# Adaptive-norm hybrid block of gated mixing, mLSTM and stick-breaking attention

A Trainium2 kernel in Tile, and a series of changes to it. Each change is traced through the code, then its result is given.

The kernel walks the 16 sequence tiles in blocks of 5, 5 and 6. Per block it normalises and modulates `x`, transposes it into `hT`, and projects it on the TensorEngine with weights split into high and low parts. For each of three head pairs, `c_evac` fills `Qst` and `Kst` and queues the value tiles that `values` puts into `Vst`, and `interleave` alternates the attention generator `stick` with filler generators that project the other branches into DRAM scratch such as `qkT_d` and `gate_d`; `bv_proj` fills `vb_d` after the three pairs. After the blocks, a second phase reloads that scratch, runs the mLSTM recurrence chunk by chunk and weaves it with the output projection. Semaphores come from tracked data dependencies; tiles of one tag share `bufs` slots, taken in the order of their first writes in the code, and `tc.issue_after` adds a few further order edges.

## The inputs

The reference program's inputs, by name, type and shape:

~~~text
x: float32 [1, 2048, 1024]
c: float32 [1, 1024]
norm_g: float32 [1, 1024]
w_ada: float32 [1, 1024, 3072]
b_ada: float32 [1, 3072]
w_in: float32 [1, 1024, 4232]
ga_v_norm: float32 [1, 4, 64]
ga_ws: float32 [1, 4, 128, 128]
ga_bs: float32 [1, 4, 128]
mb_conv_w: float32 [1, 4, 768]
mb_conv_b: float32 [1, 768]
mb_b_i: float32 [1, 4]
mb_b_f: float32 [1, 4]
mb_h_norm: float32 [1, 4, 96]
sc_q_norm: float32 [1, 64]
sc_k_norm: float32 [1, 64]
w_out: float32 [1, 1024, 1024]
~~~

## The kernel

This version passes the check below. Parts that the changes do not touch are left out, as marked.

~~~python
from contextlib import ExitStack, contextmanager
import concourse.bass as bass
import concourse.tile as tile
from concourse import mybir
from concourse.masks import make_identity
from concourse._compat import with_exitstack
F32 = mybir.dt.float32
F32R = mybir.dt.float32r
BF16 = mybir.dt.bfloat16
AF = mybir.ActivationFunctionType
ALU = mybir.AluOpType
AX = mybir.AxisListType
PSUM = bass.MemoryType.PSUM
DRAM = bass.MemoryType.DRAM
P = 128
SEQ = 2048
NT = SEQ // P
D = 1024
KT = D // P
EPS = 1e-6
BLOCKS = [5, 5, 6]
WMAX = 392
STK = -30
T5 = 6
BB = 6
OFF = dict(au=0, av=256, az=512, bq=768, bk=1152, bv=1536, bo=1920, bz=2304, bi=2688,
           cq=2696, ck=3080, cv=3464, cz=3848)
@with_exitstack
def hybrid_block_kernel(ctx: ExitStack, tc: tile.TileContext, x, c, norm_g, w_ada, b_ada, w_in,
# ... lines 30 to 32 left out
    NBMAX = max(BLOCKS)
    HIGH = [-300]
    const = ctx.enter_context(tc.tile_pool(name="const", bufs=1))
    dram = ctx.enter_context(tc.tile_pool(name="scratch", bufs=1, space=DRAM))
    qkT_d = dram.tile([768, SEQ], F32, name="qkT_d")
    vb_d = dram.tile([SEQ, 4 * 97], F32, name="vb_d")
    gate_d = dram.tile([SEQ, 768], F32, name="gate_d")
    y_d = dram.tile([SEQ, 640], F32, name="y_d")
    ga_d = dram.tile([1, D], F32, name="ga_d")
    yb_d = dram.tile([P, 384], F32, name="yb_d")
    c_d = dram.tile([96, 4 * 97], F32, name="c_d")
    m_d = dram.tile([1, 64 * P], F32, name="m_d")
    k_d = [dram.tile([P, 2, SEQ], F32, name=f"k_d{p}") for p in range(3)]
    v_d = [dram.tile([P, NT, 2, P], F32, name=f"v_d{p}") for p in range(3)]
    vl_d = dram.tile([3 * NT, P], F32, name="vl_d")
    ident = const.tile([P, P], F32, name="ident")
    make_identity(nc, ident)
    fold = const.tile([P, 64], F32, name="fold")
    nc.vector.tensor_tensor(fold, ident[:, 0:64], ident[:, 64:128], ALU.add)
    neghalf = const.tile([P, 16], F32, name="neghalf")
    nc.gpsimd.memset(neghalf, -0.5)
    ones_sq = const.tile([P, P], F32, name="ones_sq")
    nc.vector.memset(ones_sq, 1.0)
    ones_row = ones_sq[0:1, :]
    prm = const.tile([P, 36], F32, name="prm")
    wsT = const.tile([P, 4, P], F32, name="wsT")
    vn_bc = const.tile([P, 256], F32, name="vn_bc")
    hn_bc = const.tile([P, 384], F32, name="hn_bc")
    bif_bc = const.tile([P, 2, 4], F32, name="bif_bc")
    c_act = const.tile([P, KT], F32, name="c_act")
    hscale = const.tile([P, D], F32, name="hscale")
    hshift = const.tile([P, D], F32, name="hshift")
    halo = const.tile([P, 6, 3], F32, name="halo")
    nc.gpsimd.memset(halo, 0.0)
    gates = const.tile([P, 2, NT, 4], F32, name="gates")
    vt_end = const.tile([P, 3, P], F32, name="vt_end")
    gT = const.tile([P, 64], F32, name="gT")
    ex = const.tile([P, 3, 64], F32, name="ex")
    decay = const.tile([P, 64], F32, name="decay")
    R_CW, R_CB, R_BS, R_GQ, R_GK = 0, 24, 30, 34, 35
    ps_ctx = ExitStack()
    pj_ctx = ExitStack()
    pproj = pj_ctx.enter_context(tc.tile_pool(name="pproj", bufs=3, space=PSUM, side="right"))
    pz = ps_ctx.enter_context(tc.tile_pool(name="pz", bufs=2, space=PSUM))
    pat = ps_ctx.enter_context(tc.tile_pool(name="pat", bufs=2, space=PSUM))
    pav = ps_ctx.enter_context(tc.tile_pool(name="pav", bufs=1, space=PSUM))
    lw = ExitStack()
    stg_p = lw.enter_context(tc.tile_pool(name="stg", bufs=2))
    wr_p = lw.enter_context(tc.tile_pool(name="wr", bufs=13))
    rs = ExitStack()
    rp = rs.enter_context(tc.tile_pool(name="rp", bufs=1, side="right"))
    stk = rs.enter_context(tc.tile_pool(name="stk", bufs=2, side="right"))
    tmp = rs.enter_context(tc.tile_pool(name="tmp", bufs=2, side="right"))
    Qst = rp.tile([P, NBMAX, 2, 2, P], F32R, name="Qst")
    @contextmanager
    def prio(off):
        p0 = tc.cur_priority
        tc.cur_priority = p0 + off
        yield
        tc.cur_priority = p0 + (tc.cur_priority - p0 - off)
    def flat(t):
        return t.rearrange("p a t -> p (a t)")
    def t512(name):
        return flat(tmp.tile([P, 4, P], F32, tag="t512", bufs=T5, name=name))
    xtiles = {}
    def load_x(i, j, halves=None):
        if halves is None:
            if j % 4 < 2:
                xt = tmp.tile([P, D], F32, tag="xt", name=f"xt{i}")
            else:
                xt = stk.tile([P, D], F32, tag="aT", bufs=3, name=f"xt{i}")
            nc.sync.dma_start(xt, x[0, i * P:(i + 1) * P, :])
            xtiles[i] = [[xt], None]
        else:
            for hh in range(2):
                nc.sync.dma_start(halves[hh], x[0, i * P:(i + 1) * P, hh * 512:(hh + 1) * 512])
            xtiles[i] = [halves, None]
    def rms_x(i):
        parts = xtiles[i][0]
        ssq = tmp.tile([P, 2], F32, tag="ssq", bufs=6, name=f"ssq{i}")
        for n, xp in enumerate(parts):
            junk = tmp.tile([P, D], BF16, tag="t512", bufs=T5, name=f"junk{i}_{n}")
# ... lines 115 to 121 left out
    def x_cols(i, c0, c1):
        parts = xtiles[i][0]
        return parts[0][:, c0:c1] if len(parts) == 1 else parts[c0 // 512][:, c0 % 512:(c1 - 1) % 512 + 1]
    def mod_x(i, c0, c1, eng=None):
        xc = x_cols(i, c0, c1)
        nc.vector.scalar_tensor_tensor(xc, xc, xtiles[i][1], hscale[:, c0:c1], ALU.mult, ALU.mult)
        (eng or nc.gpsimd).tensor_tensor(xc, xc, hshift[:, c0:c1], ALU.add)
    def vg_halves(i):
        return [tmp.tile([P, 2 * NBMAX * 64], F32, tag=tag, bufs=1, name=f"x{i}{tag}")[:, 0:512] for tag in ("va", "gu")]
    def get_x(i, j):
        load_x(i, j % 2)
        rms_x(i)
        for hh in range(len(xtiles[i][0])):
            w = D // len(xtiles[i][0])
            mod_x(i, hh * w, (hh + 1) * w)
    ntag = [0]
    split = {}
    def load_w(src, segs, kp):
        st = stg_p.tile([P, 2, WMAX], F32, tag="st", name=f"st{ntag[0]}_{kp}")
# ... lines 141 to 146 left out
    def weights(src, segs, kps=range(KT // 2), staged=None):
        W = sum(w for _, w in segs)
# ... lines 149 to 151 left out
        for kp in kps:
            if kp * 2 in made:
                for k in (2 * kp, 2 * kp + 1):
                    wt = wr_p.tile([P, 2, WMAX], F32R, tag="wr", name=f"wr{ntag[0]}_{k}")
                    nc.sync.dma_start(wt[:, :, :W].bitcast(F32), made[k])
                    tiles.append(wt)
                continue
            st = staged[kp] if staged else load_w(src, segs, kp)
            for a in range(2):
                wt = wr_p.tile([P, 2, WMAX], F32R, tag="wr", name=f"wr{ntag[0]}_{kp}_{a}")
                nc.scalar.copy(wt[:, 0, :W], st[:, a, :W])
                (nc.vector if a == 0 else nc.gpsimd).tensor_tensor(
                    wt[:, 1, :W], st[:, a, :W], wt[:, 0, :W].bitcast(F32), ALU.subtract)
                made[2 * kp + a] = dram.tile([P, 2, W], F32, name=f"w_d{key}_{2 * kp + a}")
# ... lines 166 to 169 left out
    def c_segs(p):
        segs = [(OFF["cq"] + p * P, P), (OFF["ck"] + p * P, P), (OFF["cv"] + p * P, P)]
        return segs + [(OFF["bi"], 8)] if p == 0 else segs
    ht_p = lw.enter_context(tc.tile_pool(name="ht", bufs=1))
    hT = ht_p.tile([P, 2, KT, NBMAX * P], F32R, name="hT")
    wad_buf = [big[:, hh * 4:hh * 4 + 4, :] for big in
               [rp.tile([P, 8, 512], F32, tag=f"kv{n}", name=f"wad{n}") for n in range(2)] for hh in range(2)]
    rows = tmp.tile([36, P], F32, tag="t512", bufs=T5, name="rows")
    crow = tmp.tile([8, P], F32, tag="t512", bufs=T5, name="crow")
    brow = [stk.tile([P, 512], F32, tag="bb", bufs=BB, name=f"brow{n}") for n in range(4)]
    for n in (2, 0, 3, 1):
        nc.gpsimd.memset(brow[n], 0.0)
    g_bc = [stk.tile([P, 512], F32, tag="bb", bufs=BB, name=f"g_bc{n}") for n in range(2)]
    def ada_load(half):
        for n, c0 in enumerate((1024 + 512 * half, 512 * half)):
            for hh in range(2):
                nc.sync.dma_start(wad_buf[2 * n + hh], w_ada[0, 512 * hh:512 * hh + 512, c0:c0 + 512]
                                  .rearrange("(k p) f -> p k f", p=P))
    def ada(half):
        cs = slice(half * 512, half * 512 + 512)
        for n, c0 in enumerate((1024 + 512 * half, 512 * half)):
            pa = flat(pat.tile([P, 4, P], F32, tag="at", name=f"pada{half}_{n}"))
            acc = brow[c0 // 512]
            w0, w1 = wad_buf[2 * n], wad_buf[2 * n + 1]
            for k in range(6):
                nc.vector.scalar_tensor_tensor(acc, (w0 if k < 4 else w1)[:, k % 4, :], c_act[:, k:k + 1], acc,
                                               ALU.mult, ALU.add)
            for k in (6, 7):
                nc.tensor.matmul(pa, lhsT=c_act[:, k:k + 1].to_broadcast([P, P]), rhs=w1[:, k % 4, :],
                                 start=k == 6, stop=False)
            nc.tensor.matmul(pa, lhsT=ones_sq, rhs=acc, start=False, stop=True)
            if n == 0:
                nc.vector.scalar_tensor_tensor(hscale[:, cs], pa, 1.0, g_bc[half], ALU.add, ALU.mult)
            else:
                nc.scalar.copy(hshift[:, cs], pa)
    nc.sync.dma_start(crow, c.rearrange("o (k p) -> (o k) p", p=P))
# ... lines 206 to 216 left out
    pcr = pat.tile([P, 4, P], F32, tag="at", name="pcr")
    nc.tensor.transpose(pcr[:, 0, 0:8], crow, ident[0:8, 0:8])
    sg0 = tmp.tile([P, KT], F32, tag="sg", bufs=1, name="sg0")
# ... lines 220 to 223 left out
    for j in range(NB0):
        halves = None
        if j == 4:
            halves = vg_halves(4)
# ... lines 228 to 238 left out
    pr = pat.tile([P, 4, P], F32, tag="at", name="pr")
    nc.tensor.transpose(pr[:, 0, 0:36], rows, ident[0:36, 0:36])
    nc.vector.tensor_copy(prm, pr[:, 0, 0:36])
    nc.vector.tensor_scalar(prm[:, R_GQ:R_GQ + 1], prm[:, R_GQ:R_GQ + 1], 0.125, None, ALU.mult)
    for j in (2, 3):
        staged[j] = load_w(w_in[0], c_segs(0), j)
    def hT_half(i, j, hh):
        cols = slice(j * P, (j + 1) * P)
        ks = slice(hh * 4, hh * 4 + 4)
        pt = (pat.tile([P, 4, P], F32, tag="at", name=f"pt{i}_{hh}") if i < BLOCKS[0] else
              pproj.tile([P, 512], F32, tag="proj", name=f"pt{i}_{hh}").rearrange("p (k t) -> p k t", k=4))
# ... lines 250 to 254 left out
    def proj_tc(ps, wt, j, W, ks=range(KT)):
        cols = slice(j * P, (j + 1) * P)
        for k in ks:
            nc.tensor.matmul(ps, lhsT=hT[:, 0, k, cols], rhs=wt[k][:, 0, :W], start=k == 0, stop=False)
            nc.tensor.matmul(ps, lhsT=hT[:, 0, k, cols], rhs=wt[k][:, 1, :W], start=False, stop=False)
            nc.tensor.matmul(ps, lhsT=hT[:, 1, k, cols], rhs=wt[k][:, 0, :W], start=False, stop=k == KT - 1)
            yield 3 * W / 2.4
    def c_proj(b, t0, nb, p):
        segs = c_segs(p)
        W = sum(w for _, w in segs)
        if t0 > 0:
            T0 = t0 * P
            for s0 in range(0, T0, 512):
                s1 = min(s0 + 512, T0)
                nc.sync.dma_start(Kst[:, :, s0:s1].bitcast(F32), k_d[p][:, :, s0:s1])
                nc.sync.dma_start(Vst[:, s0 // P:s1 // P].bitcast(F32), v_d[p][:, s0 // P:s1 // P])
        with prio(HIGH[0]):
            wt = weights(w_in[0], segs)
        for j in range(nb):
            ps = pproj.tile([P, 512], F32, tag="proj", name=f"pc{p}_{t0 + j}")
            yield from proj_tc(ps[:, :W], wt, j, W)
            nxt = c_evac(b, t0, p, j, ps)
            next(nxt)
            if j > 0:
                run(prev)
            prev = nxt
        run(prev)
    late = []
    v_before = {}
    def values(pool_after, act_after):
        b, p, i, dv, vt = late.pop(0)
        with tc.issue_after(pool_after.ins):
            nc.gpsimd.tensor_tensor(dv, dv, vt, ALU.subtract)
        dv2 = dv.rearrange("p (h d) -> p h d", h=2)
        with tc.issue_after(act_after.ins):
            nc.scalar.copy(Vst[:, i, :, 0:64], dv2)
        nc.gpsimd.tensor_tensor(Vst[:, i, :, 64:128], dv2, Vst[:, i, :, 0:64].bitcast(F32), ALU.subtract)
        if b < len(BLOCKS) - 1:
            nc.sync.dma_start(v_d[p][:, i], Vst[:, i].bitcast(F32))
    def c_evac(b, t0, p, j, ps):
# ... lines 295 to 298 left out
        sq = tmp.tile([P, 4, 64], F32, tag="sq", bufs=1, name=f"sq{p}_{i}")
        nc.scalar.activation(sq.rearrange("p a d -> p (a d)"), ps[:, 0:256], AF.Square)
        rr = tmp.tile([P, 4], F32, tag="rr", name=f"rr{p}_{i}")
# ... lines 302 to 304 left out
        dv = tmp.tile([P, P], F32, tag="dv", bufs=4, name=f"dv{p}_{i}")
        if i == 0:
            nc.gpsimd.memset(dv[0:1, :], 0.0)
        else:
            nc.sync.dma_start(dv[0:1, :], v_before[p][P - 1:P, :])
        vt = vt_end[:, p, :] if j == BLOCKS[b] - 1 else tmp.tile([P, P], F32, tag="vt", bufs=4, name=f"vt{p}_{i}")
# ... lines 311 to 313 left out
        v_before[p] = vt
        late.append((b, p, i, dv, vt))
        if j >= 2:
            values(rr_pow, v_copy)
        qk = tmp.tile([P, 4, 2, 64], F32, tag="t512", bufs=T5, name=f"qk{p}_{i}")
        nc.vector.tensor_tensor(qk, ps[:, 0:256].rearrange("p (a d) -> p a d", a=4).unsqueeze(2)
# ... lines 320 to 322 left out
        pt = pat.tile([P, 4, P], F32, tag="at", name=f"pq{p}_{i}")
# ... lines 324 to 335 left out
    def stick(p, t0, nb):
# ... lines 337 to 348 left out
        vlast = {}
        front_act, front_pool = [None], [None]
        def front(u):
            i, j, h, s0, s1 = u
            w = (s1 - s0) * P
            nm = f"{p}_{i}_{h}_{s0}"
            z = pz.tile([P, 512], F32, tag="z", name=f"z{nm}")
            kk = Kst[:, h, s0 * P:s1 * P]
            nc.tensor.matmul(z[:, :w], lhsT=Qst[:, j, 0, h, :], rhs=kk, start=True, stop=False)
            nc.tensor.matmul(z[:, :w], lhsT=Qst[:, j, 1, h, :], rhs=kk, start=False, stop=True)
            bb = stk.tile([P, 512], F32, tag="bb", bufs=BB, name=f"bb{nm}")
            front_act[0] = nc.scalar.activation(bb[:, :w], z[:, :w], AF.Sigmoid, scale=-1.0)
            if s1 == i + 1:
                front_pool[0] = nc.gpsimd.affine_select(out=bb[:, w - P:w], in_=bb[:, w - P:w], pattern=[[-1, P]],
                                        compare_op=ALU.is_gt, fill=1.0, base=0, channel_multiplier=1)
                if h == 0:
                    vlast[i] = stk.tile([P, P], F32, tag="vlast", name=f"vlast{p}_{i}")
# ... lines 366 to 368 left out
            carry[i, h] = bb[:, 0:1]
            st[u] = [bb, None]
            return 2 * w / 2.4
        def middle(u):
# ... lines 373 to 376 left out
            at = pat.tile([P, 4, P], F32, tag="at", name=f"at{nm}")
            for s in range(nb_):
                nc.tensor.transpose(at[:, s, :], bb[:, s * P:(s + 1) * P], ident)
            aT = stk.tile([P, 4, 2, P], F32R, tag="aT", bufs=3, name=f"aT{nm}")
# ... lines 381 to 384 left out
        def back(u):
            i, j, h, s0, s1 = u
            aT = st.pop(u)[1]
            if s1 == i + 1:
                acc[i, h] = pav.tile([P, 4, P], F32, tag="av", name=f"av{p}_{i}_{h}")[:, 0:2, :]
# ... lines 390 to 394 left out
            if s0 == 0:
                t1 = stk.tile([P, P], F32, tag="avs", name=f"avs{p}_{i}_{h}")
                nc.scalar.copy(t1, av[:, 1, :])
                t2 = stk.tile([P, P], F32, tag="avt", name=f"avt{p}_{i}_{h}")
                nc.vector.tensor_tensor(t2, av[:, 0, :], t1, ALU.add)
                outs[i, h] = t2
            return nb_ * 109
        def fin(u):
            i, j, h, s0, s1 = u
            if s0 != 0 or h != 1:
                return 0
            py = flat(pat.tile([P, 4, P], F32, tag="at", name=f"py{p}_{i}"))
            for hh in range(2):
                nc.tensor.matmul(py[:, hh * 64:(hh + 1) * 64], lhsT=outs.pop((i, hh)), rhs=fold, start=True, stop=True)
            yc = stk.tile([P, P], F32, tag="yc", bufs=1, name=f"yc{p}_{i}")
            nc.vector.tensor_tensor(yc, py[:, 0:P], vlast.pop(i), ALU.add)
            nc.sync.dma_start(y_d[i * P:(i + 1) * P, 256 + p * P:256 + (p + 1) * P], yc)
            return 430
        N = len(units)
        for n in range(N + 3):
            for lag, fn in ((0, front), (1, middle), (2, back), (3, fin)):
                if 0 <= n - lag < N:
                    yield fn(units[n - lag])
            if late and n >= 2:
                values(front_pool[0], front_act[0])
    def stick_cost(t0, nb):
        return sum(2 * ((i + 1) * (2 * P / 2.4 + 218) + 215) for i in range(t0, t0 + nb))
    def bqk_proj(t0, nb, half):
        with prio(HIGH[0]):
            wt = weights(w_in[0], [(OFF["bq"] + half * 384, 384)])
        n = nb * P // 2
        for mm in range(3):
            m = half * 3 + mm
            for q in range(2):
                ps = pproj.tile([P, 512], F32, tag="proj", name=f"pb{m}_{t0}_{q}")
                mc = slice(mm * P, (mm + 1) * P)
                tcs = slice(q * n, (q + 1) * n)
                for k in range(KT):
                    nc.tensor.matmul(ps[:, :n], lhsT=wt[k][:, 0, mc], rhs=hT[:, 0, k, tcs], start=k == 0, stop=False)
                    nc.tensor.matmul(ps[:, :n], lhsT=wt[k][:, 0, mc], rhs=hT[:, 1, k, tcs], start=False, stop=False)
                    nc.tensor.matmul(ps[:, :n], lhsT=wt[k][:, 1, mc], rhs=hT[:, 0, k, tcs], start=False,
                                     stop=k == KT - 1)
                    yield 3 * n / 2.4
                xb = tmp.tile([P, 64 * NBMAX + 3], F32, tag="xb", name=f"xb{m}_{t0}_{q}")
                nc.gpsimd.tensor_copy(xb[:, 0:3], halo[:, m, :])
                nc.scalar.copy(xb[:, 3:3 + n], ps[:, :n])
                nc.gpsimd.tensor_copy(halo[:, m, :], xb[:, n:n + 3])
                acc = t512(f"acc{m}_{t0}_{q}")
                nc.scalar.activation(acc[:, :n], ps[:, :n], AF.Identity, scale=prm[:, R_CW + 18 + m:R_CW + 19 + m],
                                     bias=prm[:, R_CB + m:R_CB + m + 1])
                for tap in range(3):
                    cw = prm[:, R_CW + tap * 6 + m:R_CW + tap * 6 + m + 1]
                    nc.vector.scalar_tensor_tensor(acc[:, :n], xb[:, tap:tap + n], cw, acc[:, :n], ALU.mult, ALU.add)
                sg = t512(f"sgc{m}_{t0}_{q}")
                nc.scalar.activation(sg[:, :n], acc[:, :n], AF.Sigmoid)
                nc.vector.scalar_tensor_tensor(acc[:, :n], acc[:, :n], 1.0 if m < 3 else 96.0 ** -0.5, sg[:, :n],
                                               ALU.mult, ALU.mult)
                nc.sync.dma_start(qkT_d[m * P:(m + 1) * P, t0 * P + q * n:t0 * P + (q + 1) * n], acc[:, :n])
    def bv_proj(t0, nb):
        with prio(HIGH[0]):
            wt = weights(w_in[0], [(OFF["bv"], 384)])
        for j in range(nb):
            i = t0 + j
            ps = pproj.tile([P, 512], F32, tag="proj", name=f"pv{i}")
            yield from proj_tc(ps[:, :384], wt, j, 384)
            vb = t512(f"vb{i}")
            vv = vb[:, 0:388].rearrange("p (h e) -> p h e", h=4)
            nc.gpsimd.memset(vv[:, :, 96:97], 1.0)
            nc.scalar.copy(vv[:, :, 0:96], ps[:, :384].rearrange("p (h e) -> p h e", h=4))
            nc.sync.dma_start(vb_d[i * P:(i + 1) * P, :], vb[:, 0:388])
    def bg_proj(t0, nb, half):
        c0 = half * 192
        with prio(HIGH[0]):
            wt = weights(w_in[0], [(OFF["bo"] + c0, 192), (OFF["bz"] + c0, 192)])
        for j in range(nb):
            i = t0 + j
            ps = pproj.tile([P, 512], F32, tag="proj", name=f"pg{half}_{i}")
            yield from proj_tc(ps[:, :384], wt, j, 384)
            sg = t512(f"sgg{half}_{i}")
            nc.scalar.activation(sg[:, 0:384], ps[:, 0:384], AF.Sigmoid)
            g = t512(f"gg{half}_{i}")
            nc.vector.tensor_tensor(g[:, 0:192], ps[:, 192:384], sg[:, 192:384], ALU.mult)
            nc.gpsimd.tensor_tensor(sg[:, 0:192], sg[:, 0:192], hn_bc[:, c0:c0 + 192], ALU.mult)
            nc.gpsimd.tensor_tensor(g[:, 0:192], g[:, 0:192], sg[:, 0:192], ALU.mult)
            nc.sync.dma_start(gate_d[i * P:(i + 1) * P, c0:c0 + 192], g[:, 0:192])
    def cz_proj(t0, nb):
        with prio(HIGH[0]):
            wt = weights(w_in[0], [(OFF["cz"], 384)])
        for j in range(nb):
            i = t0 + j
            ps = pproj.tile([P, 512], F32, tag="proj", name=f"pcz{i}")
            yield from proj_tc(ps[:, :384], wt, j, 384)
            sg = t512(f"sgz{i}")
            nc.scalar.activation(sg[:, 0:384], ps[:, 0:384], AF.Sigmoid)
            nc.vector.tensor_tensor(sg[:, 0:384], ps[:, 0:384], sg[:, 0:384], ALU.mult)
            nc.sync.dma_start(gate_d[i * P:(i + 1) * P, 384:768], sg[:, 0:384])
    def a_proj(t0, nb, p):
        with prio(HIGH[0]):
            wt = weights(w_in[0], [(OFF["au"] + p * P, P), (OFF["av"] + p * P, P), (OFF["az"] + p * P, P)])
        va = tmp.tile([P, 2, NBMAX, 64], F32, tag="va", bufs=1, name=f"va{p}_{t0}")
        gu = tmp.tile([P, 2, NBMAX, 64], F32, tag="gu", bufs=1, name=f"gu{p}_{t0}")
        for j in range(nb):
            i = t0 + j
            ps = pproj.tile([P, 512], F32, tag="proj", name=f"pa{p}_{i}")
            yield from proj_tc(ps[:, :384], wt, j, 384)
            t1 = t512(f"ta{p}_{i}")
            t2 = t512(f"tb{p}_{i}")
            nc.scalar.activation(t1[:, 0:256], ps[:, 0:256], AF.Square)
            nc.vector.tensor_scalar(t1[:, 0:256], t1[:, 0:256], 0.044715, 1.0, ALU.mult, ALU.add)
            nc.vector.tensor_tensor(t1[:, 0:256], ps[:, 0:256], t1[:, 0:256], ALU.mult)
            nc.scalar.activation(t1[:, 0:256], t1[:, 0:256], AF.Sigmoid, scale=1.5957691216057308)
            nc.scalar.activation(t1[:, 256:384], ps[:, 256:384], AF.Sigmoid)
            nc.vector.tensor_tensor(t2[:, 0:384], ps[:, 0:384], t1[:, 0:384], ALU.mult)
            nc.gpsimd.tensor_tensor(gu[:, :, j, :], t2[:, 0:128].rearrange("p (g d) -> p g d", g=2),
                                    t2[:, 256:384].rearrange("p (g d) -> p g d", g=2), ALU.mult)
            nc.scalar.activation(t1[:, 0:128], t2[:, 128:256], AF.Square)
            rr = tmp.tile([P, 2], F32, tag="rra", name=f"rra{p}_{i}")
            nc.vector.tensor_reduce(rr, t1[:, 0:128].rearrange("p (g d) -> p g d", g=2), AX.X, ALU.add)
            nc.gpsimd.tensor_scalar(rr, rr, 1.0 / 64, EPS, ALU.mult, ALU.add)
            nc.gpsimd.tensor_tensor(rr, rr, neghalf[:, 0:2], ALU.pow)
            for g in range(2):
                nc.vector.scalar_tensor_tensor(va[:, g, j, :], t2[:, 128 + g * 64:192 + g * 64], rr[:, g:g + 1],
                                               vn_bc[:, p * P + g * 64:p * P + g * 64 + 64], ALU.mult, ALU.mult)
        for g in range(2):
            n = nb * 64
            psp = flat(pat.tile([P, 4, P], F32, tag="at", name=f"psp{p}_{t0}_{g}"))
            nc.tensor.matmul(psp[:, :n], lhsT=wsT[:, 2 * p + g, :], rhs=va[:, g, 0:nb, :].rearrange("p j d -> p (j d)"),
                             start=True, stop=True)
            bs = prm[:, R_BS + 2 * p + g:R_BS + 2 * p + g + 1]
            gg = gu[:, g, 0:nb, :].rearrange("p j d -> p (j d)")
            nc.vector.scalar_tensor_tensor(gg, psp[:, :n], bs, gg, ALU.add, ALU.mult)
            c0 = (2 * p + g) * 64
            nc.sync.dma_start(y_d[t0 * P:(t0 + nb) * P, c0:c0 + 64].rearrange("(j p) d -> p j d", p=P),
                              gu[:, g, 0:nb, :])
    def gating():
        big = tmp.tile([P, D], F32, tag="xt", name="g_all")
        slot = [0]
        def t_(tag, shape=None):
            if shape is not None:
                return tmp.tile(shape, F32, tag=tag, bufs=1, name=tag)
            slot[0] += 1
            return big[0:64, (slot[0] - 1) * P:slot[0] * P]
        pg = flat(pat.tile([P, 4, P], F32, tag="at", name="pgate"))
# ... lines 538 to 544 left out
        nc.scalar.activation(e, e, AF.Exp, scale=-1.0)
        nc.vector.tensor_scalar(u, e, 1.0, None, ALU.add)
        nc.vector.tensor_scalar(r, u, -1.0, None, ALU.add)
        nc.vector.tensor_tensor(e, e, r, ALU.subtract)
        nc.vector.reciprocal(r, u)
# ... lines 550 to 558 left out
        pr2 = flat(pat.tile([P, 4, P], F32, tag="at", name="pgrow"))
# ... lines 560 to 571 left out
        pc = flat(pat.tile([P, 4, P], F32, tag="at", name="pgcol"))
# ... lines 573 to 578 left out
        M, wi, fl, ws = cg, iT, fT, u
        nc.vector.tensor_scalar(M, cg, col[:, 0:1], None, ALU.max)
        nc.sync.dma_start(m_d.rearrange("o (r t) -> (o r) t", t=P), M)
        nc.vector.tensor_scalar(wi, M, col[:, 0:1], -1.0, ALU.subtract, ALU.mult)
        nc.vector.scalar_tensor_tensor(fl, bc_, -1.0, M, ALU.mult, ALU.subtract)
        nc.vector.tensor_scalar(ws, g, col[:, 1:2], None, ALU.subtract)
        yield 0
        pe = flat(pat.tile([P, 4, P], F32, tag="at", name="pgex"))
# ... lines 587 to 590 left out
    def bc4(ap, n):
        return ap.unsqueeze(2).to_broadcast([ap.shape[0], 4, n])
# ... lines 593 to 598 left out
    def scores(s, qk2, pT, wT):
        for h in range(4):
            nc.tensor.matmul(s[:, h, :], lhsT=qk2[:, 4 + h, :], rhs=qk2[:, h, :], start=True, stop=True)
        nc.vector.tensor_tensor(pT, s, wT, ALU.mult)
    def weighted_k(i, kps, qk2, kw):
        for h in range(4):
            nc.tensor.transpose(kps[:, h, 0:96], qk2[:, 4 + h, :], ident[0:96, 0:96])
        nc.vector.tensor_tensor(kw, kps[:, :, 0:96], bc4(ex[:, 2, 4 * i:4 * i + 4], 96), ALU.mult)
# ... lines 607 to 617 left out
    def first_chunk():
        big = [tmp.tile([P, D], F32, tag="xt", name=f"m0_{n}") for n in range(2)]
        vg = [tmp.tile([P, 2 * NBMAX * 64], F32, tag=tag, bufs=1, name=f"m0{tag}") for tag in ("va", "gu")]
        qk2 = big[0][0:96, :].rearrange("p (a t) -> p a t", a=8)
        wT = big[1][:, 0:512].rearrange("p (h t) -> p h t", h=4)
        pT = big[1][:, 512:1024].rearrange("p (h t) -> p h t", h=4)
        vb = vg[0][:, 0:388].rearrange("p (h e) -> p h e", h=4)
        kw = vg[1][:, 0:384].rearrange("p (h e) -> p h e", h=4)
        nc.sync.dma_start(qk2, qkT_d[:, 0:P].rearrange("(a d) t -> d a t", d=96))
        nc.sync.dma_start(vb.rearrange("p h e -> p (h e)"), vb_d[0:P, :])
        nc.sync.dma_start(vg[1][:, 384:768], gate_d[0:P, 0:384])
        intra_weights(0, wT)
        yield 0
        def at(name):
            return pat.tile([P, 4, P], F32, tag="at", name=name)
        scores(at("m0s"), qk2, pT, wT)
        yield 0
        weighted_k(0, at("m0k"), qk2, kw)
        yield 0
        nps = at("m0n")
        for h in range(4):
            nc.tensor.matmul(nps[:, h, 0:97], lhsT=pT[:, h, :], rhs=vb[:, h, :], start=True, stop=True)
        nd = t512("m0nd")[:, 0:388].rearrange("p (h e) -> p h e", h=4)
        nc.vector.tensor_copy(nd, nps[:, :, 0:97])
        yield 0
        cps = at("m0c")
        for h in range(4):
            nc.tensor.matmul(cps[0:96, h, 0:97], lhsT=kw[:, h, :], rhs=vb[:, h, :], start=True, stop=True)
        C0 = t512("m0C")[0:96, 0:388]
        nc.vector.tensor_copy(C0.rearrange("p (h e) -> p h e", h=4), cps[0:96, :, 0:97])
        nc.sync.dma_start(c_d, C0)
        yield 0
        hh = big[1][:, 0:384].rearrange("p (h e) -> p h e", h=4)
        sq = big[1][:, 512:896].rearrange("p (h e) -> p h e", h=4)
        sm = tmp.tile([P, 2, 4], F32, tag="m0sm", bufs=1, name="m0sm")
        yb = vg[0][:, 0:384]
        normed(0, nd, sm[:, 0, :], hh, sq, sm[:, 1, :], vg[1][:, 384:768], yb)
        nc.sync.dma_start(yb_d, yb)
    def gate_gemv():
        acc = tmp.tile([P, D], F32, tag="xt", name="gacc")
        for n in range(2):
            cs = slice(n * 512, (n + 1) * 512)
            for k in range(KT):
                st = stg_p.tile([P, 2, WMAX], F32, tag="st", name=f"stgate{n}_{k}").rearrange("p a f -> p (a f)")
                nc.sync.dma_start(st[:, 0:512], w_ada[0, k * P:(k + 1) * P, 2048 + n * 512:2560 + n * 512])
                if k == 0:
                    nc.vector.tensor_scalar(acc[:, cs], st[:, 0:512], c_act[:, 0:1], None, ALU.mult)
                else:
                    nc.vector.scalar_tensor_tensor(acc[:, cs], st[:, 0:512], c_act[:, k:k + 1], acc[:, cs],
                                                   ALU.mult, ALU.add)
                yield 0
            pg = pproj.tile([P, 512], F32, tag="proj", name=f"pgt{n}")
            nc.tensor.matmul(pg[0:1, :], lhsT=ones_sq[:, 0:1], rhs=acc[:, cs], start=True, stop=True)
            gr = t512(f"gate{n}")
            nc.sync.dma_start(gr[0:1, :], b_ada[:, 2048 + n * 512:2560 + n * 512])
            nc.vector.tensor_tensor(gr[0:1, :], pg[0:1, :], gr[0:1, :], ALU.add)
            nc.sync.dma_start(ga_d[:, cs], gr[0:1, :])
            yield 860
    def run(g):
        for _ in g:
            pass
    def chain(*gens):
        for g in gens:
            yield from g
    def mix(a, n, g):
        for m, c in enumerate(a):
            yield c
            if m % n == n - 1:
                yield next(g, 0)
        yield from g
    def interleave(main, main_cost, side, side_cost):
        done = 0.0
        used = 0.0
        while True:
            with prio(STK):
                c = next(main, None)
            if c is None:
                break
            done += c
            while side is not None and used < done / main_cost * side_cost:
                c2 = next(side, None)
                if c2 is None:
                    side = None
                    break
                used += c2
        if side is not None:
            run(side)
    W0 = sum(w for _, w in c_segs(0))
    ps0 = []
    def mod_half(j, hh):
        mod_x(j, hh * 512, hh * 512 + 512, nc.vector if j % 2 == 0 else None)
        hT_half(j, j, hh)
    mod_half(0, 0)
    for j in range(NB0):
        if j + 1 < NB0:
            mod_half(j + 1, 0)
        if j < 3:
            ps = pproj.tile([P, 512], F32, tag="proj", name=f"pc0_{j}")
        elif j < 5:
            ps = pz.tile([P, 512], F32, tag="z", name=f"pc0_{j}")
        else:
            ps = flat(pav.tile([P, 4, P], F32, tag="av", name=f"pc0_{j}"))
        ps0.append(ps)
        run(proj_tc(ps[:, :W0], wt0, j, W0, range(0, 4)))
    ada(1)
    wt0 += weights(w_in[0], c_segs(0), range(2, 4), staged)
    nc.sync.dma_start(vn_bc, ga_v_norm.rearrange("o g d -> o (g d)").broadcast_to([P, 256]))
    nc.sync.dma_start(hn_bc, mb_h_norm.rearrange("o g d -> o (g d)").broadcast_to([P, 384]))
    nc.sync.dma_start(bif_bc[:, 0, :], mb_b_i.broadcast_to([P, 4]))
    nc.sync.dma_start(bif_bc[:, 1, :], mb_b_f.broadcast_to([P, 4]))
    wsl = tmp.tile([P, 4, P], F32, tag="t512", bufs=T5, name="wsl")
    nc.sync.dma_start(wsl, ga_ws[0].rearrange("g t s -> t g s"))
    pw = pat.tile([P, 4, P], F32, tag="at", name="pw")
# ... lines 731 to 735 left out
    Kst = rp.tile([P, 2, SEQ], F32R, tag="kv0", name="Kst")
    Vst = rp.tile([P, NT, 2, P], F32R, tag="kv1", name="Vst")
    mod_half(0, 1)
    ev = []
    for j in range(NB0):
        if j + 1 < NB0:
            mod_half(j + 1, 1)
        run(proj_tc(ps0[j][:, :W0], wt0, j, W0, range(4, 8)))
        ev.append(c_evac(0, 0, 0, j, ps0[j]))
        next(ev[j])
        if j > 0:
            run(ev[j - 1])
    run(ev[-1])
    t0 = 0
    for b, nb in enumerate(BLOCKS):
        last = b == len(BLOCKS) - 1
        chunk = nb * KT * 3 * 384 / 2.4
        HIGH[0] = 0 if b == 0 else -4000
        fillers = [
            (chain(bqk_proj(t0, nb, 0), bqk_proj(t0, nb, 1), bg_proj(t0, nb, 0)), 3),
            (chain(bg_proj(t0, nb, 1), cz_proj(t0, nb), a_proj(t0, nb, 0)), 3),
            (a_proj(t0, nb, 1), 1),
        ]
        if b == 1:
            fillers[0] = (mix(fillers[0][0], 8, gate_gemv()), 3)
        if last:
            fillers[0] = (mix(fillers[0][0], 36, gating()), 3)
            fillers[1] = (mix(fillers[1][0], 14, first_chunk()), 3)
        for p in range(3):
            if p > 0:
                run(c_proj(b, t0, nb, p))
            if b == 0 and p == 0:
                HIGH[0] = -400
            if p == 2 and not last:
                get_x(t0 + nb, 0)
                get_x(t0 + nb + 1, 1)
            interleave(stick(p, t0, nb), stick_cost(t0, nb), fillers[p][0], fillers[p][1] * chunk)
        tail = bv_proj(t0, nb)
        if last:
            run(tail)
        else:
            t1, n1 = t0 + nb, BLOCKS[b + 1]
            for m, _ in enumerate(chain(tail, c_proj(b + 1, t1, n1, 0))):
                j = m // KT - 1
                if 0 <= j < n1 and m % KT in (1, 5):
                    if m % KT == 1 and j + 2 < n1:
                        get_x(t1 + j + 2, j + 2)
                    hT_half(t1 + j, j, m % KT // 4)
        t0 += nb
    rs.close()
    lw.close()
    ps_ctx.close()
    pj_ctx.close()
    ld = ctx.enter_context(tc.tile_pool(name="ld", bufs=2))
    wk = ctx.enter_context(tc.tile_pool(name="wk", bufs=2, side="right"))
    wo_p = ctx.enter_context(tc.tile_pool(name="wo", bufs=1, side="right"))
    psS = ctx.enter_context(tc.tile_pool(name="psS", bufs=1, space=PSUM, side="right"))
    psN = ctx.enter_context(tc.tile_pool(name="psN", bufs=1, space=PSUM, side="right"))
    psK = ctx.enter_context(tc.tile_pool(name="psK", bufs=1, space=PSUM, side="right"))
    wo = [wo_p.tile([P, 2, D], F32R, tag=f"wo{k}", name=f"wo{k}") for k in range(KT)]
    wst = [ld.tile([P, 2, D], F32, tag=f"wst{kp}", bufs=1, name=f"wst{kp}") for kp in range(KT // 2)]
    def split_wo(k, n):
        cs = slice(n * 512, (n + 1) * 512)
        src = wst[k // 2][:, k % 2, cs]
        nc.scalar.copy(wo[k][:, 0, cs], src)
        (nc.gpsimd if k % 2 else nc.vector).tensor_tensor(wo[k][:, 1, cs], src, wo[k][:, 0, cs].bitcast(F32),
                                                          ALU.subtract)
    nds = {}
    loaded = {}
    yTs = {}
    def load(i):
        rws = slice(i * P, (i + 1) * P)
        qk2 = vb = None
        if i > 0:
            qk2 = ld.tile([96, 8, P], F32, tag="qk2", name=f"qk2_{i}")
            nc.sync.dma_start(qk2, qkT_d[:, rws].rearrange("(a d) t -> d a t", d=96))
            vb = ld.tile([P, 4, 97], F32, tag="vb", name=f"vbl{i}")
            nc.sync.dma_start(vb.rearrange("p h e -> p (h e)"), vb_d[rws, :])
        gt = ld.tile([P, 768], F32, tag="gt", name=f"gt{i}")
        if i == 0:
            nc.sync.dma_start(gt[:, 384:768], gate_d[rws, 384:768])
        else:
            nc.sync.dma_start(gt, gate_d[rws, :])
        y = ld.tile([P, D], F32, tag="y", name=f"y{i}")
# ... lines 820 to 823 left out
        xt = ld.tile([P, D], F32, tag="x", name=f"xo{i}")
        nc.sync.dma_start(xt, x[0, rws, :])
        loaded[i] = qk2, vb, gt, y, xt
    def mlstm(i):
        qk2, vb = loaded[i][0:2]
        Cp = CT[0]
        wT = wk.tile([P, 4, P], F32, tag="wT", name=f"wT{i}")
        intra_weights(i, wT)
        pT = wk.tile([P, 4, P], F32, tag="pT", bufs=1, name=f"pT{i}")
        scores(psS.tile([P, 4, P], F32, tag="s", name=f"s{i}"), qk2, pT, wT)
        yield
        if i < NT - 1:
            kw = wk.tile([P, 4, 96], F32, tag="kw", bufs=1, name=f"kw{i}")
            weighted_k(i, psK.tile([P, 4, P], F32, tag="k", name=f"k{i}"), qk2, kw)
            yield
        ips = psI.tile([P, 4, P], F32, tag="i", name=f"i{i}")
        for h in range(4):
            nc.tensor.matmul(ips[:, h, 0:97], lhsT=qk2[:, h, :], rhs=Cp[:, h, :], start=True, stop=True)
        nd = wk.tile([P, 4, 97], F32, tag="nd", name=f"nd{i}")
        nc.vector.tensor_tensor(nd, ips[:, :, 0:97], bc4(ex[:, 0, 4 * i:4 * i + 4], 97), ALU.mult)
        yield
        nps = psN.tile([P, 4, P], F32, tag="n", name=f"n{i}")
# ... lines 846 to 849 left out
        if i < NT - 1:
            yield
            cps = psK.tile([P, 4, P], F32, tag="k", name=f"c{i}")
            for h in range(4):
                nc.tensor.matmul(cps[0:96, h, 0:97], lhsT=kw[:, h, :], rhs=vb[:, h, :], start=True, stop=True)
            Cn = wk.tile([96, 4, 97], F32, tag="C", name=f"C{i}")
# ... lines 856 to 858 left out
    def mixed(i):
        gt, y, xt = loaded[i][2:]
        nc.gpsimd.tensor_tensor(y[:, 640:1024], y[:, 640:1024], gt[:, 384:768], ALU.mult)
        if i > 0:
            hh = wkb.tile([P, 4, 96], F32, tag="hh", name=f"hh{i}")
            sq = wkb.tile([P, 4, 96], F32, tag="sq", name=f"sqo{i}")
            sm = wkb.tile([P, 2, 4], F32, tag="sm", name=f"sm{i}")
            normed(i, nds.pop(i), sm[:, 0, :], hh, sq, sm[:, 1, :], gt[:, 0:384], y[:, 256:640])
    def turned(i):
        y = loaded[i][3]
        yT = wkb.tile([P, 2, KT, P], F32R, tag="yT", name=f"yT{i}")
        yTs[i] = yT
        for hf in (0, 1):
            pt = psT.tile([P, 4, P], F32, tag="t", name=f"pty{i}_{hf}")
# ... lines 873 to 879 left out
    def out_proj(i, ns=range(2)):
        yT, xt = yTs[i], loaded[i][4]
        for n in ns:
            cs = slice(n * 512, (n + 1) * 512)
            po = psO.tile([P, 512], F32, tag="o", name=f"po{i}_{n}")
            for k in range(KT):
                nc.tensor.matmul(po, lhsT=yT[:, 0, k, :], rhs=wo[k][:, 0, cs], start=k == 0, stop=False)
                nc.tensor.matmul(po, lhsT=yT[:, 0, k, :], rhs=wo[k][:, 1, cs], start=False, stop=False)
                nc.tensor.matmul(po, lhsT=yT[:, 1, k, :], rhs=wo[k][:, 0, cs], start=False, stop=k == KT - 1)
                if k == KT - 1:
                    o = wkb.tile([P, 512], F32, tag="o", name=f"o{i}_{n}")
                    parts = 1 if i < NT - 1 or n == 0 else 2
                    for q in range(parts):
                        w = 512 // parts
                        oc = slice(q * w, (q + 1) * w)
                        gc = slice(n * 512 + q * w, n * 512 + (q + 1) * w)
                        nc.vector.tensor_tensor(o[:, oc], po[:, oc], gate_bc[:, gc], ALU.mult)
                        (nc.gpsimd if i < NT - 1 else nc.vector).tensor_tensor(o[:, oc], o[:, oc], xt[:, gc], ALU.add)
                        nc.sync.dma_start(out[0, i * P:(i + 1) * P, gc], o[:, oc])
                yield
    def chunk_ahead(i):
        yield from mlstm(i)
        mixed(i)
        yield
        yield from turned(i)
    def weave(main, side, at):
        for m, _ in enumerate(main):
            if m in at:
                next(side, None)
        run(side)
    for kp in range(KT // 2):
        if kp == 1:
# ... lines 912 to 914 left out
    C0 = wk.tile([96, 4, 97], F32, tag="C", name="C0")
    nc.sync.dma_start(C0.rearrange("p h e -> p (h e)"), c_d)
    CT = [C0]
    wkb = ctx.enter_context(tc.tile_pool(name="wkb", bufs=2, side="right"))
    psO = ctx.enter_context(tc.tile_pool(name="psO", bufs=2, space=PSUM))
    psT = ctx.enter_context(tc.tile_pool(name="psT", bufs=2, space=PSUM))
    psI = ctx.enter_context(tc.tile_pool(name="psI", bufs=1, space=PSUM))
    mixed(0)
    run(turned(0))
    for k in range(KT):
        split_wo(k, 0)
    gate_bc = wkb.tile([P, D], F32, tag="gate", bufs=1, name="gate_bc")
    nc.sync.dma_start(gate_bc, ga_d.broadcast_to([P, D]))
    run(out_proj(0, [0]))
    for k in range(KT):
        split_wo(k, 1)
    ahead = chunk_ahead(1)
    for _ in range(6):
        next(ahead)
    run(out_proj(0, [1]))
    run(ahead)
    for i in range(1, NT):
        if i + 1 < NT:
            load(i + 1)
            weave(out_proj(i), chunk_ahead(i + 1), (0, 2, 4, 6, 8, 10, 13, 15))
        else:
            run(out_proj(i))
_INS = ["x", "c", "norm_g", "w_ada", "b_ada", "w_in", "ga_v_norm", "ga_ws", "ga_bs", "mb_conv_w", "mb_conv_b",
        "mb_b_i", "mb_b_f", "mb_h_norm", "sc_q_norm", "sc_k_norm", "w_out"]
_OUTS = [((1, 2048, 1024), "float32")]
def kernel(**inputs):
# ... lines 946 to 949 left out
    from concourse.bass_utils import run_bass_kernel_spmd as _run
    nc = _bacc.Bacc("TRN2", target_bir_lowering=False, num_devices=1, dynamic_dma_scratch_size=4096)
    arrays, args = {}, []
    for name in _INS:
        a = _np.ascontiguousarray(inputs[name])
        arrays[f"in_{name}_dram"] = a
        args.append(nc.dram_tensor(f"in_{name}_dram", a.shape, _mybir.dt.from_np(a.dtype), kind="ExternalInput").ap())
    for i, (shape, dtype) in enumerate(_OUTS):
        dt = _mybir.dt.from_np(_np.dtype(dtype))
        args.append(nc.dram_tensor(f"out_{i}_dram", shape, dt, kind="ExternalOutput").ap())
# ... lines 960 to 964 left out
~~~

## The check

Each version is built for the chip and then run in the instruction-level simulator with its race detector on. The run must end, and the outputs must be finite and agree with the reference within bounds. A version can fail by a data race (a PSUM bank conflict among them), a semaphore race, a deadlock, NaN or inf, wrong values, a read of memory that it has not written, or a refusal by the build. The simulator fills memory that was never written with NaN and refuses most reads of bytes that still belong to an earlier tile. Tile gives a tile its slot at its first write; tiles of one tag take their slots in the order in which the code first writes them, while other ready work may be reordered; a deadlock over slots is found when the kernel is built.

## Change 1, to the kernel above

~~~diff
--- before.py
+++ after.py
@@ -415,8 +415,6 @@
             for lag, fn in ((0, front), (1, middle), (2, back), (3, fin)):
                 if 0 <= n - lag < N:
                     yield fn(units[n - lag])
-            if late and n >= 2:
-                values(front_pool[0], front_act[0])
     def stick_cost(t0, nb):
         return sum(2 * ((i + 1) * (2 * P / 2.4 + 218) + 215) for i in range(t0, t0 + nb))
     def bqk_proj(t0, nb, half):
@@ -770,10 +768,8 @@
                 get_x(t0 + nb, 0)
                 get_x(t0 + nb + 1, 1)
             interleave(stick(p, t0, nb), stick_cost(t0, nb), fillers[p][0], fillers[p][1] * chunk)
-        tail = bv_proj(t0, nb)
-        if last:
-            run(tail)
-        else:
+        if not last:
+            tail = bv_proj(t0, nb)
             t1, n1 = t0 + nb, BLOCKS[b + 1]
             for m, _ in enumerate(chain(tail, c_proj(b + 1, t1, n1, 0))):
                 j = m // KT - 1
~~~

The change removes the `values` call from the unit loop of `stick` and creates and runs `bv_proj` only for blocks other than the last. Two things are to be checked: whether every `Vst` tile is filled from `late` before `back` reads it, and whether every row of `vb_d` that `load` reads has been written.

`c_evac` appends one entry per tile to `late` and pops one under `if j >= 2`, so each block-0 pass of 5 tiles appends 5 and pops 3. Three passes leave 15 − 9 = 6. `late.pop(0)` takes the oldest, so the last entry of `p` = 1 and all five of `p` = 2 remain: `stick` for `p` = 2 would read `Vst` without its own values. Rows 1280 to 2047 of `vb_d` have no writer either. Both are faults of a run; the build stops earlier.

Six entries need six `dv` tiles against `bufs=4`. The fourth of `p` = 2 waits for the oldest, popped at `j` = 2 of block 1, whose `nc.scalar.copy` follows that tile's `v_copy` into a `vt`. All 4 `vt` slots belong to tiles 0 to 3 of `p` = 2. The first is popped at `j` = 3, its subtract after that tile's `rr_pow`, which needs a fourth "proj" tile. The 3 "proj" slots hold projections whose `v_copy` lacks a `vt`. The circle is closed.

Verdict: it deadlocks.

Result: the version deadlocked.

~~~text
DeadlockException: Deadlock detected!
Tile dv2_3_3268 (needed by I-3269, InstDMACopy from kernel.py::309) is waiting for a slot of tag 'dv' of pool 'tmp' (bufs=4); all of that tag's slots are held by dv1_4_2033, dv2_0_3127, dv2_1_3166, dv2_2_3215.
Tile wr13_5_4533 (needed by I-4534, InstDMACopy from kernel.py::156) is waiting for a slot of tag 'wr' of pool 'wr' (bufs=13); all of that tag's slots are held by wr12_0_4221, wr12_1_4223, wr12_2_4225, wr12_3_4227, wr12_4_4229, wr12_5_4231, wr12_6_4233, wr12_7_4235, wr13_0_4523, wr13_1_4525, wr13_2_4527, wr13_3_4529, wr13_4_4531.
Tile xt11_7406 (needed by I-7407, InstDMACopy from kernel.py::104) is waiting for a slot of tag 'xt' of pool 'tmp' (bufs=2); all of that tag's slots are held by gacc_4596, xt10_7397.
[cut]
~~~

## Change 2, to the kernel above

~~~diff
--- before.py
+++ after.py
@@ -685,7 +685,7 @@
             if m % n == n - 1:
                 yield next(g, 0)
         yield from g
-    def interleave(main, main_cost, side, side_cost):
+    def interleave(main, main_cost, side, side_cost, more=False):
         done = 0.0
         used = 0.0
         while True:
@@ -700,7 +700,7 @@
                     side = None
                     break
                 used += c2
-        if side is not None:
+        if side is not None and not more:
             run(side)
     W0 = sum(w for _, w in c_segs(0))
     ps0 = []
@@ -759,8 +759,10 @@
         if b == 1:
             fillers[0] = (mix(fillers[0][0], 8, gate_gemv()), 3)
         if last:
-            fillers[0] = (mix(fillers[0][0], 36, gating()), 3)
-            fillers[1] = (mix(fillers[1][0], 14, first_chunk()), 3)
+            side = chain(mix(chain(bqk_proj(t0, nb, 0), bqk_proj(t0, nb, 1), bg_proj(t0, nb, 0)), 36, gating()),
+                         mix(chain(bg_proj(t0, nb, 1), cz_proj(t0, nb), a_proj(t0, nb, 0)), 14, first_chunk()),
+                         a_proj(t0, nb, 1), bv_proj(t0, nb))
+            fillers = [(side, 8 / 3)] * 3
         for p in range(3):
             if p > 0:
                 run(c_proj(b, t0, nb, p))
@@ -770,10 +772,8 @@
                 get_x(t0 + nb, 0)
                 get_x(t0 + nb + 1, 1)
             interleave(stick(p, t0, nb), stick_cost(t0, nb), fillers[p][0], fillers[p][1] * chunk)
-        tail = bv_proj(t0, nb)
-        if last:
-            run(tail)
-        else:
+        if not last:
+            tail = bv_proj(t0, nb)
             t1, n1 = t0 + nb, BLOCKS[b + 1]
             for m, _ in enumerate(chain(tail, c_proj(b + 1, t1, n1, 0))):
                 j = m // KT - 1
~~~

The change joins the last block's fillers and its `bv_proj` into one generator, `side`, shared by three `interleave` calls, and adds a `more` argument, by default False. Two things are to be checked: whether `c_proj` can get its `wr` and `proj` slots given where `side` stands when it runs, and whether `bv_proj` writes the last block's `vb_d` rows before `load` reads them.

At `p` = 0 the last block's `interleave` call passes no `more`, so once `stick` ends, `if side is not None and not more:` reaches `run(side)`. All eight projections, `gating` and `first_chunk` are then issued with their evacuations. `c_proj` for `p` = 1 asks for 8 of 13 `wr` slots and, tile by tile, for the 3 "proj" slots. Every reader of an earlier tile of either tag already stands before it in the code, so it waits on nothing that comes later. At `p` = 1 and 2 `next(side, None)` gives None, and `stick` runs on alone.

`bv_proj(t0, nb)` is the last member of `chain`, with `t0` = 10 and `nb` = 6, and writes `vb_d` rows 1280 to 2047. Blocks 0 and 1 still run it as `tail` for rows 0 to 1279. `load` fetches its rows after the block loop, and the tracked dependency on `vb_d` orders each fetch behind the write.

Verdict: it passes the check.

Result: the version passed the check.

## Change 3, to the kernel above

~~~diff
--- before.py
+++ after.py
@@ -770,10 +770,8 @@
                 get_x(t0 + nb, 0)
                 get_x(t0 + nb + 1, 1)
             interleave(stick(p, t0, nb), stick_cost(t0, nb), fillers[p][0], fillers[p][1] * chunk)
-        tail = bv_proj(t0, nb)
-        if last:
-            run(tail)
-        else:
+        if not last:
+            tail = bv_proj(t0, nb)
             t1, n1 = t0 + nb, BLOCKS[b + 1]
             for m, _ in enumerate(chain(tail, c_proj(b + 1, t1, n1, 0))):
                 j = m // KT - 1
~~~

The change creates and runs `bv_proj` only for blocks other than the last, with the rest of the block loop as before. Two things are to be checked: whether each `vb_d` row that `load` fetches for `mlstm` has been written by some call, and whether the last block's three `interleave` calls still run all their `fillers` to the end.

The line that writes `vb_d` is `nc.sync.dma_start(vb_d[i * P:(i + 1) * P, :], vb[:, 0:388])` in `bv_proj`, for `i` from `t0` to `t0 + nb - 1`. `BLOCKS = [5, 5, 6]` gives `t0` = 0, 5 and 10. `bv_proj` is created only under `if not last:`, so it covers tiles 0 to 9, rows 0 to 1279. `load(i)` fetches `vb_d[rws, :]` for every `i > 0` up to 15. `load(10)`, called in trip `i` = 9 of the final loop, reads rows 1280 to 1407: 128 × 388 elements that no instruction has written, all NaN in the simulator.

In `interleave`, `if side is not None:` with `run(side)` still drains each filler. The last block's three hold `bqk_proj`, `bg_proj`, `cz_proj`, `a_proj`, `gating` and `first_chunk`. None of them is `bv_proj`, so draining them leaves six tiles unwritten. `mlstm(10)` takes this `vb` as `rhs` of its matmuls into `cps`, so a chip would compute from scratch that the kernel never wrote as well.

Verdict: it produces NaN or inf.

Result: the version produced NaN or inf.

~~~text
NonfiniteError: vb_d_61 has 49664 nan elements, 100%
~~~

## Change 4, on top of change 2

~~~diff
--- before.py
+++ after.py
@@ -771,7 +771,7 @@
             if p == 2 and not last:
                 get_x(t0 + nb, 0)
                 get_x(t0 + nb + 1, 1)
-            interleave(stick(p, t0, nb), stick_cost(t0, nb), fillers[p][0], fillers[p][1] * chunk)
+            interleave(stick(p, t0, nb), stick_cost(t0, nb), fillers[p][0], fillers[p][1] * chunk, last and p < 2)
         if not last:
             tail = bv_proj(t0, nb)
             t1, n1 = t0 + nb, BLOCKS[b + 1]
~~~

The change passes `last and p < 2` as `more`, so in the last block the first two `interleave` calls leave any unfinished part of `side` to the next. Two things are to be checked: whether `bv_proj` has written the last block's `vb_d` rows before `load` reads them, and whether `c_proj` can get `wr` and `proj` slots while `side` is suspended.

`bv_proj(t0, nb)` ends the chain, and the `p` = 2 call passes `more` as False, so `run(side)` would finish what is left of it, and `vb_d` rows 1280 to 2047 would be written ahead of every `load` that reads them. That place is in order.

At `p` = 0 `more` is True, so `side` stops when `used` meets its budget of 8/3 `chunk`. Each projection costs one `chunk`, 48 yields of 480. The two `bqk_proj` take 2, so the stop falls inside `bg_proj(t0, nb, 0)`, two thirds through, with tiles `j` = 4 and 5 still to read its 8 `wr` tiles.

`c_proj` for `p` = 1 then wants 8 more, and 13 − 8 leaves 5. Its sixth waits for a `bg_proj` slot, freed only by the matmuls of `j` = 4 and 5. Their "proj" tiles follow all six of `c_proj` in the order of the code. One of the 3 "proj" slots stays with `bg_proj` and two go to `c_proj`, whose third tile waits. Its first stops at `k` = 5 for the missing sixth `wr` tile, which closes the circle.

Verdict: it deadlocks.

Result: the version deadlocked.

~~~text
DeadlockException: Deadlock detected!
Tile wr27_5_10422 (needed by I-10423, InstDMACopy from kernel.py::156) is waiting for a slot of tag 'wr' of pool 'wr' (bufs=13); all of that tag's slots are held by wr26_0_10051, wr26_1_10053, wr26_2_10055, wr26_3_10057, wr26_4_10059, wr26_5_10061, wr26_6_10063, wr26_7_10065, wr27_0_10412, wr27_1_10414, wr27_2_10416, wr27_3_10418, wr27_4_10420.
Tile m0_1_11100 (needed by I-11106, InstDMACopy from kernel.py::594) is waiting for a slot of tag 'xt' of pool 'tmp' (bufs=2); all of that tag's slots are held by g_all_9277, m0_0_11099.
Tile pc1_12_10515 (needed by I-10516, InstMatmult from kernel.py::258) is waiting for a slot of tag 'proj' of pool 'pproj' (bufs=3); all of that tag's slots are held by pc1_10_10428, pc1_11_10467, pg0_13_10337.
[cut]
~~~
